# A change to a kernel

A Trainium2 kernel in raw Bass. Each change is traced through the code before it is run; then its result is given, and at the end why.

## The inputs

From the reference program:

~~~python
D_MODEL = 1024
BATCH = 1
SEQ = 512
DEPTH = 2
DEC_BATCH = 8
DEC_SEQ = 4
PAST_LEN = 2048
PAGE_SIZE = 128
SSM_GROUP = 16
N_GROUPS = D_MODEL // SSM_GROUP
SSM_STATE = 64
HEAD_DIM = 64
N_HEADS = D_MODEL // HEAD_DIM
N_KV_HEADS = 4
Q_PER_KV = N_HEADS // N_KV_HEADS
WINDOW = 128
NUM_BUCKETS = 32
MAX_DISTANCE = 128
D_FF = ((8 * D_MODEL // 3 + 127) // 128) * 128
CONV_WIDTH = 3
PLE_DIM = 256
N_A_LAYERS = DEPTH // 2
N_B_LAYERS = DEPTH - N_A_LAYERS
EPS = 1e-6
kernel_name = 'yoco_s5_swa_sink_convffn_step'
~~~

The reference program's inputs, by name, type and shape:

~~~text
x_prompt: float32 [1, 512, 1024]
x_sample: float32 [8, 4, 1024]
state_ssm_re: float32 [1, 8, 64, 64]
state_ssm_im: float32 [1, 8, 64, 64]
state_ffn_conv: float32 [2, 8, 2, 5632]
cache_k_win: float32 [8, 128, 4, 64]
cache_v_win: float32 [8, 128, 4, 64]
p_prompt: float32 [2, 1, 512, 256]
p_sample: float32 [2, 8, 4, 256]
g_mix: float32 [2, 1024]
g_ffn: float32 [2, 1024]
g_ple: float32 [2, 1024]
ssm_lam_re: float32 [1, 64, 64]
ssm_lam_im: float32 [1, 64, 64]
ssm_log_dt: float32 [1, 64]
ssm_b_re: float32 [1, 64, 64, 16]
ssm_b_im: float32 [1, 64, 64, 16]
ssm_c_re: float32 [1, 64, 16, 64]
ssm_c_im: float32 [1, 64, 16, 64]
ssm_d: float32 [1, 1024]
w_glu: float32 [1, 1024, 2048]
b_glu: float32 [1, 2048]
g_kv: float32 [1024]
w_k: float32 [1024, 256]
w_v: float32 [1024, 256]
k_norm: float32 [64]
w_q: float32 [1, 1024, 1024]
q_norm: float32 [1, 64]
sinks: float32 [1, 16]
w_o: float32 [1, 1024, 1024]
rel_bias: float32 [32, 16]
w_up: float32 [2, 1024, 5632]
conv_w: float32 [2, 3, 5632]
conv_b: float32 [2, 5632]
w_down: float32 [2, 2816, 1024]
w_ple_in: float32 [2, 256, 1024]
w_ple_gate: float32 [2, 1024, 1024]
~~~

## The kernel

This version passes the check below. Parts that the changes do not touch are left out, as marked.

~~~python
import math
from contextlib import ExitStack
import numpy as np
import concourse.bass as bass
from concourse import mybir
F32 = mybir.dt.float32
F32R = mybir.dt.float32r
I32 = mybir.dt.int32
ALU = mybir.AluOpType
ACT = mybir.ActivationFunctionType
AX_X = mybir.AxisListType.X
P = 128
D = 1024
KC = D // P
SEQ = 512
NSEQ = 8
STEPS = 4
NTOK = SEQ + NSEQ * STEPS
HT = NTOK // 2
HP = SEQ // 2
# ... lines 21 to 39 left out
NBUCK = 32
MAXD = 128
PLE = 256
SLOT = 11
# ... lines 44 to 54 left out
def constants():
    c = np.zeros((P, C_W), np.float32)
    c[:, C_ID:C_ID + P] = np.eye(P, dtype=np.float32)
    for x in range(BW):
        d = BW - P - 1 - x
        if 0 <= d <= WIN:
            half = NBUCK // 2
            if d < half:
                b = d
            else:
                f = np.log(np.float32(d) / np.float32(half)) / np.float32(math.log(MAXD / half))
                b = min(half + int(np.float32(f) * np.float32(NBUCK - half)), NBUCK - 1)
# ... lines 67 to 82 left out
        self.eng, self.sem, self.base, self.k, self.i, self.per = eng, sem, 0, 0, None, 0
# ... lines 84 to 95 left out
def build(nc, x_prompt, x_sample, state_ssm_re, state_ssm_im, state_ffn_conv, cache_k_win, cache_v_win,
# ... lines 97 to 99 left out
          y_prompt, y_sample, ssm_re_p, ssm_im_p, ssm_re_s, ssm_im_s, conv_p, conv_s,
          k_win_p, v_win_p, k_win_s, v_win_s):
    with ExitStack() as ctx:
        sems = {}
        def shared(name):
# ... lines 105 to 111 left out
                    return "norm_total", int(stage[1]) - 1
                if what == "h":
                    return "residual_added", KC * (int(stage[1]) - 1)
                return "norm_" + what, KC * ("n1", "n2", "n3", "xq", "n4", "n5").index(stage)
            if stage in ("up0", "up1"):
                return "up_" + what, FC * int(stage[2]) * (2 if what in ("tail", "last", "newest", "tap") else 1)
            if stage in ("ple0", "ple1"):
# ... lines 119 to 125 stand in the diff
                sems[name] = ctx.enter_context(nc.semaphore(name))
            return sems[name]
        def before(name):
            return shared(name)[1]
        base = (nc.sbuf_base + 31) // 32 * 32
        room = (nc.sbuf_usable_end - base) // 32 * 32
        ctx.enter_context(nc.sbuf_tensor("arena", [P, room // 4 - 8], F32))
# ... lines 133 to 141 left out
        H = perm("H", [P, KC, NTOK])
        n_at = perm.at
        NH = perm("NH", [P, KC, NTOK], F32R)
        nl_at = perm.at
        NL = perm("NL", [P, KC, NTOK], F32R)
# ... lines 147 to 149 left out
        SPL = perm("SPL", [P, 2, 2, SLOT, P], F32R)
        wk_at = perm.at
        WK = perm("WK", [P, 4, WKW])
        RSTD = perm("RSTD", [P, NTOK])
# ... lines 154 to 162 left out
        NEW = WK[:, 1, 0:NTOK]
        GATE = WK[:, 2, 0:NTOK]
        SG = WK[:, 3, 0:NTOK]
# ... lines 166 to 187 left out
        XS = nc.alloc_sbuf_tensor_at("XS", [P, CH, D], F32, offset=perm.at)
# ... lines 189 to 222 left out
        PTH = ff("PTH", [P, 2, NTOK], F32R)
        PTL = ff("PTL", [P, 2, NTOK], F32R)
        CT = ff("CT", [P, 2 * FC, 18])
        CSP = CT[:, :, 0:2 * NSEQ]
        TT = ff("TT", [P, NTOK])
# ... lines 228 to 231 left out
        YS = yst("YS", [P, 4, D])
        YSS = yst("YSS", [32, D])
        HSMP = yst("HSMP", [P, KC, 32])
# ... lines 235 to 266 left out
        ACC = ctx.enter_context(nc.psum_tensor("ACC", [P, 4, 512], F32))
        SS = ctx.enter_context(nc.psum_tensor("SS", [P, 2, 512], F32))
        MI = ctx.enter_context(nc.psum_tensor("MI", [P, 2, 512], F32))
# ... lines 270 to 283 left out
        def acc(u):
            return ACC[:, 2 * u:2 * u + 2, 0:HT]
# ... lines 286 to 332 left out
        def _(sp):
# ... lines 334 to 370 left out
            def stream(name, parts, begin=0):
                def turn(i, free):
                    for u in range(2):
                        if free:
                            sp.wait_ge(sem("split_done"), i * 2 + (strip_of(name, u) - 1))
                        todo = parts(i, u)
                        for dst, src in todo:
                            sp.dma_start(dst, src).then_inc(LOAD[u], 64 // len(todo))
# ... lines 379 to 447 left out
        def _(pool):
# ... lines 449 to 499 left out
            pool.wait_ge(sem("h_ready"), KC)
            def split(name, i, u, kt, count):
# ... lines 502 to 507 left out
                PIN.tensor_scalar(hi, RAW[:, u, 0:kt, :], 1.0, 1.0, ALU.mult, ALU.mult).then_inc(sem("high_done"), 1)
                pool.wait_ge(sem("high_done"), n + 1)
                PIN.tensor_tensor(lo, RAW[:, u, 0:kt, :], hi.bitcast(F32), ALU.subtract).then_inc(sem("split_done"), 1)
# ... lines 511 to 526 left out
            def scale(g):
                w0, w = span(g)
# ... lines 529 to 533 left out
            for name, n in order:
                kt = {"down": SLOT, "ple": KC + 2}.get(name.rstrip("01"), KC)
# ... lines 536 to 549 left out
        def _(pe):
            mm = nc.tensor.matmul
            tr = nc.tensor.transpose
            def turn(out, in_, rows):
                return tr(out, in_, IDN[0:rows, 0:rows])
# ... lines 555 to 557 left out
            mm(SS[:, 0, 64:96], SEL[:], LD2[:], start=True, stop=True).then_inc(sem("lam_turned"), 1)
            pe.wait_ge(sem("g_in"), 16)
            mm(SS[:, 1, :], SEL[:], G2[:], start=True, stop=True).then_inc(sem("g_made"), 1)
# ... lines 561 to 585 left out
            turn(ACC[:, 0, 0:V_N], VECS[:], V_N).then_inc(sem("vec_made"), 1)
# ... lines 587 to 610 left out
            def turn_b(f):
                pe.wait_ge(sem("pc_ready"), f // 4 + 1)
                pe.wait_ge(sem("uz_done"), len(XG))
                for x in range(2):
                    if f:
                        pe.wait_ge(sem("bt_done"), 2 * f + x - 1)
# ... lines 617 to 620 left out
                    last.then_inc(sem("bt_made"), 1)
# ... lines 622 to 635 left out
            def inputs(f):
                pe.wait_ge(sem("bt_done"), 2 * f + 2)
                if f:
                    pe.wait_ge(sem("v_taken"), f)
                    pe.wait_ge(sem("vsm_done"), f)
# ... lines 641 to 650 left out
            def outputs(f):
# ... lines 652 to 662 left out
                pe.wait_ge(sem("h_ready"), f + 1)
# ... lines 664 to 670 left out
                last.then_inc(sem("y_made"), 1)
            def turn_z(f):
                pe.wait_ge(sem("y_taken"), f + 1)
                if f >= 2:
                    pe.wait_ge(sem("z_split"), f - 1)
# ... lines 676 to 679 left out
                last.then_inc(sem("z_turned"), 1)
# ... lines 681 to 703 left out
            def strip(name, i, u, per=2):
                pe.wait_ge(sem("split_done"), i * per + (strip_of(name, u) + 1))
            def glu(i, between=(None, None)):
                for u in range(2):
# ... lines 708 to 711 left out
                    product(u, acc(u), KC, 0, ZH, ZL, True, True).then_inc(sem("strip_done"), 1)
            pe.wait_ge(sem("v_taken"), KC)
            pe.wait_ge(sem("vsm_done"), KC)
# ... lines 715 to 717 left out
            product(0, acc(0), 2, KC - 2, ZH, ZL, False, True, w0=KC - 2, ready="z_split").then_inc(sem("strip_done"), 1)
# ... lines 719 to 726 left out
            product(1, acc(1), KC, 0, ZH, ZL, True, True).then_inc(sem("strip_done"), 1)
# ... lines 728 to 731 left out
            mm(MI[0:16, 0, 0:BW], RB[:], OHB[:], start=True, stop=True).then_inc(sem("rb_made"), 1)
            with pe.Fori(2, KC - 1) as i:
                glu(i)
            def turn_past(l):
# ... lines 736 to 739 left out
                for c in range(2 * FC):
                    turn(MI[:, c // FC, 16 * (c % FC):16 * (c % FC) + 16], CST[:, P * c:P * c + P], 16)
                for c in range(2):
                    last = turn(MI[:, c, 16 * FC:16 * FC + 32], PST[0:32, 4, P * c:P * c + P], 32)
                last.then_inc(sem("cs_turned%d" % l), 1)
            def turn_ple(l):
                pe.wait_ge(sem("cs_done%d" % l), 1 + before("cs_done%d" % l))
                pe.wait_ge(sem("cs_low%d" % l), 1 + before("cs_low%d" % l))
                for c in range(2):
                    for b in range(4):
                        last = turn(MI[:, c, P * b:P * b + P], PST[:, b, P * c:P * c + P], P)
                last.then_inc(sem("p_made%d" % l), 1)
            glu(KC - 1, between=(turn_past, turn_ple))
            def up(l):
                name, norm = "up%d" % l, "n%d" % (1 + 3 * l)
                def one(i, s_, u, ready=None):
                    strip(name, i, u)
                    return product(u, up_acc(s_, u), KC, 0, NH, NL, True, True, ready=ready).then_inc(sem("strip_done"), 1)
# ... lines 758 to 760 left out
                one(0, 0, 0, norm + "_split")
# ... lines 762 to 764 left out
                one(0, 0, 1)
                pe.wait_ge(sem(norm + "_root"), 1 + before(norm + "_root"))
                one(1, 1, 0)
                pe.wait_ge(sem("p_done%d" % l), 1 + before("p_done%d" % l))
                one(1, 1, 1)
                with pe.Fori(1, FC // 2) as j:
                    for s_ in range(2):
                        pe.wait_ge(sem(name + "_low"), j * 2 + (s_ - 1) + before(name + "_low"))
                        one(j * 2 + s_, s_, 0)
                        pe.wait_ge(sem(name + "_prod"), j * 2 + (s_ - 1) + before(name + "_prod"))
                        one(j * 2 + s_, s_, 1)
            def down(l):
                name, norm, upn = "down%d" % l, "n%d" % (2 + 3 * l), "up%d" % l
                def turn_last(g):
# ... lines 779 to 783 left out
                    for c in range(4):
                        last = turn(MI[0:18, g % 2, P * c:P * c + P], CT[:, 4 * g + c, :], P)
                    last.then_inc(sem("ct_made%d" % l), 1)
                def one(i, v, first=False, start=False, groups=((), ())):
                    for u in range(2):
                        pe.wait_ge(sem("split_done"), i * 4 + (strip_of(name, 2 * v + u) + 1))
                        if u == 0 and not start:
                            pe.wait_ge(sem(norm + "_h"), i * 2 + (v - 1) + before(norm + "_h"))
                        last = product(u, acc(v), SLOT, SLOT * u, AH, AL, u == 0, u == 1,
                                       ready=upn + "_low" if first else None)
                        last.then_inc(sem("strip_done"), 1)
                        for g in groups[u]:
                            turn_last(g)
                pe.wait_ge(sem(upn + "_low"), FC - 1 + before(upn + "_low"))
                one(0, 0, True, True, groups=((0, 1), (2, 3)))
                one(0, 1, False, True, groups=((4, 5), (6, 7)))
                one(1, 0, groups=((8, 9), (10,)))
                one(1, 1)
                with pe.Fori(2, KC // 2) as i:
                    one(i, 0)
                    one(i, 1)
            def ple(l):
                name, norm = "ple%d" % l, "n%d" % (3 + 3 * l)
                def one(i, u, ready=None, start=False):
                    strip(name, i, u)
                    if not start:
                        pe.wait_ge(sem(norm + "_h"), i * 2 + (u - 1) + before(norm + "_h"))
                    product(u, acc(u), KC, 0, NH, NL, True, True, ready=ready)
                    if ready:
                        total("n%d" % (2 + 3 * l))
                        pe.wait_ge(sem("ct_done%d" % l), FC // 2 + before("ct_done%d" % l))
                    else:
                        pe.wait_ge(sem(name + "_in"), i * 2 + u + before(name + "_in"))
                    product(u, MI[:, :, 0:HT], 2, 0, PTH, PTL, True, True, w0=KC).then_inc(sem("strip_done"), 1)
# ... lines 818 to 823 stand in the diff
                        pe.wait_ge(sem("y_done"), m)
                    for b in range(4):
                        at_ = HT * (b // 2) + P * (b % 2)
                        last = turn(SS[:, u, P * b:P * b + P], (SQ, TT[:])[u][:, at_:at_ + P], P)
# ... lines 828 to 834 stand in the diff
                    one(i, 1)
# ... lines 836 to 845 stand in the diff
            pe.wait_ge(sem("n3_h"), KC - 1 + before("n3_h"))
            def head_sums(n):
                pe.wait_ge(sem("head_sq"), n + 1)
                for h in range(2):
                    last = mm(SS[:, h, 0:HT], BONES[:], SQ[:, HT * h:HT * h + HT], start=True, stop=True)
                last.then_inc(sem("head_summed"), 1)
            def turn_values(c):
# ... lines 853 to 857 left out
                for b in range(4):
                    last = turn(MI[:, 0, P * b:P * b + P], VT[:, c, block_at(b):block_at(b) + P], P)
                last.then_inc(sem("tok_made"), 1)
            def turn_samples():
                pe.wait_ge(sem("tok_done"), 2)
                pe.wait_ge(sem("head_done"), KC + 2)
                for c in range(2):
                    turn(MI[0:32, 0, P * c:P * c + P], KN[:, c, SEQ:NTOK], P)
                    last = turn(MI[0:32, 0, 256 + P * c:256 + P * c + P], VTS[:, c, :], P)
                last.then_inc(sem("tok_made"), 1)
            def turn_keys():
                pe.wait_ge(sem("tok_done"), 3)
                for c in range(2):
                    last = turn(MI[:, 0, P * c:P * c + P], KN[:, c, SEQ - P:SEQ], P)
                last.then_inc(sem("tok_made"), 1)
            def turn_cache(hf):
# ... lines 874 to 876 left out
                for p2 in range(2):
                    for b in range(4):
                        last = turn(MI[:, p2, P * b:P * b + P], KCS[:, b, P * p2:P * p2 + P], P)
                last.then_inc(sem("kct_made"), 1)
            for s in range(KC):
# ... lines 882 to 884 left out
                product(s % 2, acc(s % 2), KC, 0, XQH, XQL, True, True,
# ... lines 886 to 892 left out
            for s in range(3):
                pe.wait_ge(sem("split_done"), strip_of("kv", s) + 1)
                pe.wait_ge(sem("kvq_taken"), s + KC - 1)
                product(s % 2, acc(s % 2), KC, 0, NH, NL, True, True,
# ... lines 897 to 899 left out
            S = ACC[:].rearrange("p (g a) (b n) -> p g (a b) n", g=2, b=2)
            def scores(g):
                if g >= 2:
                    pe.wait_ge(sem("att_max"), 4 * (g - 1))
                if units[g] is None:
                    pe.wait_ge(sem("smp_placed"), 1)
                    for p2 in range(2):
                        for b in range(NSEQ):
                            for a in range(2):
                                rows = head_rows(a)
                                mm(S[:, g % 2, 2 * a + p2, 0:P], QM[rows, p2, b, :], KCT[rows, p2, b, :],
                                   start=b == 0, stop=b == NSEQ - 1, skip_group_check=True)
                        for a in range(2):
                            rows = head_rows(a)
                            last = mm(S[:, g % 2, 2 * a + p2, P:P + 32], QC[rows, p2, :], KN[rows, p2, SEQ:NTOK],
                                      start=True, stop=True, skip_group_check=True)
                else:
                    p2, r0, n = units[g]
                    k0, tok = span(g)[0], block_at(n)
                    for j in range(2):
                        for a in range(2):
                            rows = head_rows(a)
                            last = mm(S[:, g % 2, 2 * a + j, k0:2 * P], QN[rows, 4 * p2 + r0 + j, tok:tok + P],
                                      KN[rows, p2, P * (n - 1) + k0:P * (n + 1)], start=True, stop=True, skip_group_check=True)
                last.then_inc(sem("att_scored"), 1)
            def turn_probs(g):
# ... lines 926 to 928 left out
                for kb in range(span(g)[0] // P, 2):
                    for j in range(4):
                        n = 32 if units[g] is None and kb else P
                        last = turn(MI[0:n, kb, P * j:P * j + P], probs(g)[:, j, P * kb:P * kb + n], P)
# ... lines 933 to 969 left out
            product(1, acc(1), 6, 2, NH, NL, False, True, w0=2).then_inc(sem("strip_done"), 1)
# ... lines 971 to 984 left out
            def wo(i, u):
                strip("wo", i, u)
                pe.wait_ge(sem("n4_h"), i * 2 + (u - 1) + before("n4_h"))
                product(u, acc(u), KC, 0, XQH, XQL, True, True).then_inc(sem("strip_done"), 1)
# ... lines 989 to 996 left out
            product(0, acc(0), 2, 6, XQH, XQL, False, True, w0=6).then_inc(sem("strip_done"), 1)
            product(1, acc(1), 6, 2, XQH, XQL, False, True, w0=2).then_inc(sem("strip_done"), 1)
# ... lines 999 to 1009 left out
        def _(act):
            chain = Chain(act, sem("act_chain"))
            A = nc.scalar.activation
            def copy(out, in_, **kw):
                return A(out, in_, ACT.Copy, **kw)
# ... lines 1015 to 1017 left out
            def square(name, m, src, first=False):
# ... lines 1019 to 1021 left out
                A(SQ, src, ACT.Square).then_inc(sem(name + "_sq"), 1)
            def high_square(name, m, g0, dst, first=False):
# ... lines 1024 to 1027 left out
                A(dst[:, m, :], H[:, m, :], ACT.Copy, scale=gain).then_inc(sem(name + "_high"), 1)
                A(SQ, H[:, m, :], ACT.Square).then_inc(sem(name + "_sq"), 1)
            def root(name):
# ... lines 1031 to 1034 left out
                A(halves(RSTD[:]), SS[:, :, 0:HT], ACT.Sqrt, bias=EPSB[:], scale=1.0 / D).then_inc(sem(name + "_root"), 1)
            def high(name, of, g0, dst):
                with act.Fori(0, KC) as i:
                    act.wait_ge(sem(of + "_h"), i + 1 + before(of + "_h"))
                    A(dst[:, i, :], H[:, i, :], ACT.Copy, scale=VEC[:, bass.ds(i + g0, 1)]).then_inc(sem(name + "_high"), 1)
# ... lines 1040 to 1052 left out
            copy(GS[:], SS[:, 1, :]).then_inc(sem("g_copied"), 1)
# ... lines 1054 to 1056 left out
            for j in range(CH):
# ... lines 1058 to 1060 left out
                A(junk, XS[0:NC_, j, :], ACT.Square, accum_out=SSQ[0:NC_, j:j + 1]).then_inc(sem("x_squared"), 1)
            act.wait_ge(sem("ones_set"), 1)
            act.wait_ge(sem("x_squared"), CH)
            A(RST[0:NC_, :], SSQ[0:NC_, :], ACT.Sqrt, bias=EPSB[0:NC_, :], scale=1.0 / D).then_inc(sem("rs_root"), 1)
            for r in range(2):
                act.wait_ge(sem("c_made"), r + 1)
                copy(CA[:, r, :, 0, :], ACC[:, r, :].rearrange("p (q c) -> p q c", c=CG), scale=1.0 - 2.0 * r).then_inc(sem("c_turned"), 1)
# ... lines 1068 to 1081 left out
            for g, (h, b0, n) in enumerate(XG):
# ... lines 1083 to 1089 left out
                copy(UZ[:, b0:b0 + n, :].rearrange("p b c -> p (b c)"), MI[:, g % 2, 0:NC_ * n]).then_inc(sem("uz_done"), 1)
            act.wait_ge(sem("vec_made"), 1)
            copy(VEC[:], ACC[:, 0, 0:V_N]).then_inc(sem("vec_done"), 1)
            act.wait_ge(sem("cp_made"), 1)
            copy(CP[:].rearrange("p l v c -> p (l v c)"), ACC[:, 1, 0:352]).then_inc(sem("vec_done"), 1)
# ... lines 1095 to 1103 left out
            def turned_b(f):
                for x in range(2):
                    act.wait_ge(sem("bt_made"), 2 * f + x + 1)
                    q0 = FQ * f + 2 * x
                    copy(PC[:, q0:q0 + 2].rearrange("p q r j c -> p (q r j c)"), MI[:, x, :]).then_inc(sem("bt_done"), 1)
            def kernels(h, src):
# ... lines 1110 to 1113 left out
                copy(KKE[:, :, CH - 1:, :], src.rearrange("p (f t c) -> p f t c", f=KC // 2, c=CG)).then_inc(sem("kk_taken"), 1)
# ... lines 1115 to 1125 left out
            def samples(f):
# ... lines 1127 to 1130 left out
                last.then_inc(sem("vsm_done"), 1)
                if f >= 2:
                    act.wait_ge(sem("y_made"), f - 1)
# ... lines 1134 to 1136 left out
            def high_z(f):
                act.wait_ge(sem("z_turned"), f + 1)
# ... lines 1139 to 1144 left out
                last.then_inc(sem("z_high"), 1)
            def gelu(f):
                act.wait_ge(sem("y_made"), f + 1)
                copy(FS[:, :, FQ * f:FQ * f + FQ], HSV[:, f % 2, :, :, NU_])
                if f:
                    act.wait_ge(sem("z_turned"), f)
# ... lines 1151 to 1178 left out
            copy(VSO[:].rearrange("p r h n -> p (r h n)"), MI[:, 0, :]).then_inc(sem("fs_out"), 1)
# ... lines 1180 to 1193 left out
            def gate(i):
                act.wait_ge(sem("strip_done"), i * 2 + 1)
                act.wait_ge(sem("glu_taken1"), i)
                A(halves(SG), acc(0), ACT.Sigmoid, bias=VEC[:, bass.ds(i + (V_BGLU + KC), 1)]).then_inc(sem("glu_taken0"), 1)
            act.wait_ge(sem("strip_done"), 1)
            act.wait_ge(sem("z_split"), KC)
            A(halves(SG), acc(0), ACT.Sigmoid, bias=VEC[:, V_BGLU + KC:V_BGLU + KC + 1]).then_inc(sem("glu_taken0"), 1)
# ... lines 1201 to 1203 left out
            copy(RBR[:], MI[0:16, 0, 0:BW]).then_inc(sem("rb_done"), 1)
# ... lines 1205 to 1223 left out
            def up(l):
                name, n0, norm = "up%d" % l, first["up%d" % l], "n%d" % (1 + 3 * l)
                root(norm)
                def past(i, u):
                    copy(WK[:, u, 2 + SEQ:EXT].rearrange("p (b s) -> p b s", s=6)[:, :, 0:2],
                         CSP[:, i + FC * u, :].rearrange("p (b s) -> p b s", s=2)).then_inc(sem(name + "_last"), 1)
                def taps(i, s_, u):
# ... lines 1231 to 1233 left out
                    copy(up_conv(s_, u), E[:, 2:2 + CONV], scale=CP[:, l, 3, bass.ds(ch, 1)]).then_inc(sem(name + "_newest"), 1)
                    copy(CT[:, ch, :].rearrange("p (j s) -> p j s", s=2),
                         E[:, TAIL0:TAIL0 + 54].rearrange("p (j s) -> p j s", s=6)[:, :, 0:2]).then_inc(sem(name + "_tail"), 1)
                def body(i, s_, end=False):
                    taps(i, s_, 0)
                    act.wait_ge(sem(name + "_cg"), i + 1 + before(name + "_cg"))
                    A(WK[:, 2, 0:CONV], up_conv(s_, 0), ACT.Silu, bias=CP[:, l, 0, bass.ds(i, 1)]).then_inc(sem(name + "_silu"), 1)
# ... lines 1241 to 1244 left out
                    copy(halves(AH[:, i, :]), up_acc(s_, 0)).then_inc(sem(name + "_high"), 1)
# ... lines 1246 to 1249 left out
                with act.Fori(0, FC // 2 - 1) as j:
# ... lines 1251 to 1254 left out
            def down(l):
                norm, g0 = "n%d" % (2 + 3 * l), V_GPLE + KC * l
                def take_last(g):
# ... lines 1258 to 1262 left out
                    copy(CTO[:, b, :], MI[0:18, b, :]).then_inc(sem("ct_done%d" % l), 1)
# ... lines 1264 to 1267 left out
                def high_square(m):
# ... lines 1269 to 1271 left out
                    A(NH[:, m, :], H[:, m, :], ACT.Copy, scale=gain).then_inc(sem(norm + "_high"), 1)
                    A(SQ, H[:, m, :], ACT.Square).then_inc(sem(norm + "_sq"), 1)
# ... lines 1274 to 1281 left out
                with act.Fori(2, KC) as i:
# ... lines 1283 to 1285 left out
            def ple(l):
                name, norm, nxt, n0 = "ple%d" % l, "n%d" % (2 + 3 * l), "n%d" % (3 + 3 * l), first["ple%d" % l]
                root(norm)
                def one(m, start=False):
                    act.wait_ge(sem(name + "_raw"), m + 1 + before(name + "_raw"))
                    if not start:
                        act.wait_ge(sem(name + "_in"), m + before(name + "_in"))
                def sig(m, u):
                    A(SG, GATE, ACT.Sigmoid).then_inc(sem(name + "_sig"), 1)
                def take_result(m, u):
                    act.wait_ge(sem("y_turned"), m + 1)
                    cols = slice(P * m, P * m + P) if isinstance(m, int) else bass.ds(m * P, P)
                    copy(YS[:, :, cols], SS[:, u, :].rearrange("p (b n) -> p b n", b=4)).then_inc(sem("y_done"), 1)
                def send(i):
                    act.wait_ge(sem("y_done"), i * 2 + 2)
                    cols = slice(2 * P * i, 2 * P * i + 2 * P) if isinstance(i, int) else bass.ds(i * 2 * P, 2 * P)
                    act.dma_start(y_prompt[0].rearrange("(b p) n -> p b n", p=P)[:, :, cols], YS[:, :, cols]).then_inc(sem("y_out"), 16)
                if l == 0:
                    for m in range(KC):
                        if m:
                            high_square(nxt, m - 1, V_GMIX + KC, XQH, m == 1)
                        one(m, m == 0)
                        sig(m, m % 2)
                        act.dma_start(BIAS[COPIES * m:COPIES * m + COPIES],
                                      window(0, 16, COPIES * m, COPIES, 256).rearrange("h t s -> t h s")).then_inc(sem("bias_in"), 16)
                else:
                    one(0, True)
                    sig(0, 0)
# ... lines 1314 to 1331 stand in the diff
            act.dma_start(BM[:], consts[:, C_BM:C_BM + 32 + RQ]).then_inc(sem("snk_in"), 16)
            with nc.allow_non_contiguous_dma(reason="a few small vectors"):
                act.dma_start(SNK[:], sinks.to_broadcast([P, 16])).then_inc(sem("snk_in"), 16)
            def load_cache(hf):
                act.dma_start(KCS[:], cache_k_win[4 * hf:4 * hf + 4].rearrange("b s k d -> s b (k d)")).then_inc(sem("kc_in"), 16)
            def take_cache(hf):
                act.wait_ge(sem("kct_made"), hf + 1)
                copy(KCT[:, :, 4 * hf:4 * hf + 4, :].rearrange("p c b n -> p c (b n)"), MI[:]).then_inc(sem("kct_done"), 1)
# ... lines 1340 to 1343 left out
            high("xq", "n3", V_GKV, NH)
            act.dma_start(VCS[:], cache_v_win.rearrange("b s k d -> s b (k d)")).then_inc(sem("vc_in"), 16)
            def head_square(n):
# ... lines 1347 to 1349 left out
                A(SQ, src, ACT.Square).then_inc(sem("head_sq"), 1)
            def head_root(n):
# ... lines 1352 to 1354 left out
                A(halves(SG), SS[:, :, 0:HT], ACT.Sqrt, bias=EPSB[:], scale=1.0 / HD).then_inc(sem("head_root"), 1)
# ... lines 1356 to 1369 left out
            def take_values(c):
                act.wait_ge(sem("tok_made"), c + 1)
                copy(VTOK[:, :, P * c:P * c + P], MI[:, 0, :].rearrange("p (b n) -> p b n", b=4)).then_inc(sem("tok_done"), 1)
            def take_samples():
                act.wait_ge(sem("tok_made"), 3)
                copy(KVS[:].rearrange("p a n -> p (a n)"), MI[0:32, 0, :]).then_inc(sem("tok_done"), 1)
            def take_keys():
                act.wait_ge(sem("tok_made"), 4)
                copy(KTP[:], MI[:, 0, 0:256]).then_inc(sem("tok_done"), 1)
            take_values(0)
            head_root(KC + 1)
            def exps(g):
                w0, w = span(g)
                act.wait_ge(sem("att_neg"), g + 1)
                for j in range(4):
                    A(probs(g)[:, j, w0:w], probs(g)[:, j, w0:w], ACT.Exp, bias=SM[:, g % 3, 1, j:j + 1],
                      accum_out=SM[:, g % 3, 2, j:j + 1])
                A(SM[:, g % 3, 3, :], SM[:, g % 3, 3, :], ACT.Exp).then_inc(sem("att_exp"), 1)
            def take_turned(g):
# ... lines 1389 to 1391 left out
                if units[g] is None:
                    copy(PTR[:, g % 2, 0, :], MI[:, 0, :])
                    copy(PTR[0:32, g % 2, 1, :], MI[0:32, 1, :]).then_inc(sem("att_pt"), 1)
                else:
                    kb = span(g)[0] // P
                    copy(PTR[:, g % 2, kb:2, :], MI[:, kb:2, :]).then_inc(sem("att_pt"), 1)
# ... lines 1398 to 1407 left out
            load_ffn(1)
            high_square("n4", 0, V_GFFN + KC, NH, True)
            with act.Fori(1, KC - 2) as i:
                high_square("n4", i, V_GFFN + KC, NH)
            take_small(1)
            for m in (KC - 2, KC - 1):
                high_square("n4", m, V_GFFN + KC, NH)
# ... lines 1415 to 1425 stand in the diff
            chain = Chain(dve, sem("dve_chain"))
            link = chain.link
            T = nc.vector.tensor_tensor
            TS = nc.vector.tensor_scalar
            cp = nc.vector.tensor_copy
            def STT(out, in0, scalar, in1, op0, op1):
                return nc.vector.scalar_tensor_tensor(out=out, in0=in0, scalar=scalar, in1=in1, op0=op0, op1=op1)
# ... lines 1433 to 1438 left out
            cp(PR[:, LR:LR + 2, :].rearrange("p a q -> p (a q)"), SS[:, 0, 0:64])
            cp(pr(X0), SS[:, 0, 64:96]).then_inc(sem("lam_taken"), 1)
# ... lines 1441 to 1608 left out
            def scan(f):
# ... lines 1610 to 1612 left out
                dve.wait_ge(sem("vsm_done"), f + 1)
# ... lines 1614 to 1618 left out
                last.then_inc(sem("v_taken"), 1)
                dve.wait_ge(sem("v_taken"), f + 1)
# ... lines 1621 to 1632 left out
                T(HSV[:, par, 1, :, NSEQ + 1:NU_ + 1], V[:, 1], T2[:, 0], A_).then_inc(sem("h_ready"), 1)
                dve.wait_ge(sem("h_ready"), f + 1)
            def rest(f):
                dve.wait_ge(sem("z_high"), f + 1)
# ... lines 1637 to 1644 left out
                last.then_inc(sem("z_split"), 1)
# ... lines 1646 to 1664 left out
            def glu(i):
# ... lines 1666 to 1668 left out
                STT(halves(NEW), acc(1), bias, halves(SG), A_, M_).then_inc(sem("glu_taken1"), 1)
                dve.wait_ge(sem("glu_taken1"), i + 1)
                T(H[:, i, :], H[:, i, :], NEW, A_).then_inc(sem("n1_h"), 1)
# ... lines 1672 to 1690 left out
            def low(name, m, g0, hi, lo):
                dve.wait_ge(sem(name + "_high"), m + 1 + before(name + "_high"))
                gain = VEC[:, g0 + m:g0 + m + 1] if isinstance(m, int) else VEC[:, bass.ds(m + g0, 1)]
                STT(lo[:, m, :], H[:, m, :], gain, hi[:, m, :].bitcast(F32), M_, S_).then_inc(sem(name + "_split"), 1)
# ... lines 1695 to 1701 left out
            low("n1", KC - 1, V_GFFN, NH, NL)
            def up(l):
# ... lines 1704 to 1710 left out
                def conv(i, s_, u):
# ... lines 1712 to 1714 left out
                    T(E[:, 2:2 + SEQ].rearrange("p (h t) -> p h t", h=2), a[:, :, 0:HP], halves(RSTD[:])[:, :, 0:HP], M_)
                    T(E[:, 2 + SEQ:EXT].rearrange("p (h b s) -> p h b s", h=2, s=6)[:, :, :, 2:6],
                      a[:, :, HP:HT].rearrange("p h (b t) -> p h b t", t=STEPS),
                      halves(RSTD[:])[:, :, HP:HT].rearrange("p h (b t) -> p h b t", t=STEPS), M_).then_inc(sem(what), 1)
# ... lines 1719 to 1722 left out
                def body(i, s_):
# ... lines 1724 to 1728 left out
                    STT(out[:, :, 0:HP], C[:, 0:SEQ].rearrange("p (h t) -> p h t", h=2), bias,
# ... lines 1730 to 1732 left out
                    STT(out[:, :, HP:HT].rearrange("p h (b t) -> p h b t", t=STEPS), smp(up_conv2(s_)), bias,
# ... lines 1734 to 1739 left out
                with dve.Fori(0, FC // 2) as j:
                    body(j * 2, 0)
                    body(j * 2 + 1, 1)
            def add_chunks(stage, norm, per, g0=None):
                def two(i):
                    for u in range(2):
                        dve.wait_ge(sem("strip_done"), i * (2 * per) + (first[stage] + per * (u + 1)))
                        T(halves(H[:, i * 2 + u, :]), acc(u), halves(H[:, i * 2 + u, :]), A_).then_inc(sem(norm + "_h"), 1)
                        if g0 is not None:
                            dve.wait_ge(sem(norm + "_h"), i * 2 + (u + 1) + before(norm + "_h"))
                            low(norm, i * 2 + u, g0, NH, NL)
# ... lines 1751 to 1753 left out
                with dve.Fori(0, KC // 2 - 1) as i:
# ... lines 1755 to 1758 left out
            def ple(l):
# ... lines 1760 to 1762 left out
                def one(i, u):
                    m = i * 2 + u
                    dve.wait_ge(sem("strip_done"), m + (n0 + 1))
                    T(halves(GATE), acc(u), halves(RSTD[:]), M_).then_inc(sem(name + "_raw"), 1)
                    dve.wait_ge(sem(name + "_sig"), m + 1 + before(name + "_sig"))
                    T(halves(NEW), MI[:, :, 0:HT], halves(SG), M_).then_inc(sem(name + "_in"), 1)
                    dve.wait_ge(sem(name + "_in"), m + 1 + before(name + "_in"))
                    if l == 0:
                        T(H[:, m, :], H[:, m, :], NEW, A_).then_inc(sem(nxt + "_h"), 1)
                    else:
                        T((SQ, TT[:])[u], H[:, m, :], NEW, A_)
                        T(HSMP[:, m, :].rearrange("p (h t) -> p h t", h=2), halves(H[:, m, :])[:, :, HP:HT],
                          halves(NEW)[:, :, HP:HT], A_).then_inc(sem(nxt + "_h"), 1)
                    dve.wait_ge(sem(nxt + "_h"), m + 1 + before(nxt + "_h"))
                if l == 0:
                    link(nc.vector.memset(SQS[:], 0.0))
                with dve.Fori(0, KC // 2 - 1) as i:
                    for u in range(2):
                        one(i, u)
                        if l == 0:
                            low(nxt, i * 2 + u, V_GMIX + KC, XQH, XQL)
                            add_squares(nxt, i * 2 + u)
                one(KC // 2 - 1, 0)
# ... lines 1786 to 1792 stand in the diff
            add_chunks("down0", "n2", 2, V_GPLE)
            ple(0)
            add_squares("n3", KC - 1)
            reciprocal_root("n3")
            link(TS(VEC[:, V_QN:V_QN + 1], VEC[:, V_QN:V_QN + 1], HD ** -0.5, None, M_))
            def head(n):
                dve.wait_ge(sem("head_root"), n + 1)
                link(nc.vector.reciprocal(SG, SG))
                row, g = (QN[:, n, :], V_QN) if n < KC else (KN[:, n - KC, :], V_KN)
                STT(row, row, VEC[:, g:g + 1], SG, M_, M_).then_inc(sem("head_done"), 1)
# ... lines 1803 to 1813 left out
            def evict(s):
# ... lines 1815 to 1817 left out
                a, rs, c = acc(s % 2), halves(RSTD[:]), (s - KC) // 2
                if s < KC:
                    last = T(halves(QN[:, s, :]), a, rs, M_)
                elif s % 2 == 0:
                    T(KN[:, c, 0:SEQ].rearrange("p (h t) -> p h t", h=2), a[:, :, 0:HP], rs[:, :, 0:HP], M_)
                    last = T(KN[:, c, SEQ:NTOK].rearrange("p (h t) -> p h t", h=2), a[:, :, HP:HT], rs[:, :, HP:HT], M_)
                else:
                    T(halves(VT[:, c, :]), a, rs, M_)
                    last = T(VTS[:, c, :].rearrange("p (h t) -> p h t", h=2), a[:, :, HP:HT], rs[:, :, HP:HT], M_)
                last.then_inc(sem("kvq_taken"), 1)
            for s in range(KC + 2):
# ... lines 1829 to 1831 left out
                if 1 <= s <= 4:
                    for m in (2 * s - 2, 2 * s - 1):
                        low("xq", m, V_GKV, NH, NL)
# ... lines 1835 to 1837 left out
            S = ACC[:].rearrange("p (g a) (b n) -> p g (a b) n", g=2, b=2)
            def slots(x):
                return x.rearrange("p (a j) -> p a j", a=2)
            def maxima(g):
                w0, w = span(g)
# ... lines 1843 to 1846 left out
                for j in range(4):
                    if units[g] is None:
                        bias = SBI[:, 2 * (j % 2) + j // 2, :]
                    else:
                        p2, r0, n = units[g]
                        bias = BIAS[:, 4 * (2 * p2 + j // 2) + r0 + j % 2, w0:w]
                    nc.vector.tensor_tensor_reduce(out=probs(g)[:, j, w0:w], in0=S[:, g % 2, j, w0:w], in1=bias, scale=1.0,
# ... lines 1854 to 1867 left out
            def rest(g):
                dve.wait_ge(sem("att_out"), g + 1)
                for where, src in outputs_of(g, SS):
# ... lines 1871 to 1873 left out
                for where, src in outputs_of(g, SS):
# ... lines 1875 to 1914 left out
~~~

## The check

Each version is built for the chip and then run in the instruction-level simulator with its race detector on. The run must end, and the outputs must be finite and agree with the reference within bounds. A version can fail by a data race, a semaphore race, a deadlock, NaN or inf, wrong values, a read of memory that it has not written, or a refusal by the build. The simulator fills memory that was never written with NaN and refuses most reads of bytes that still belong to an earlier tile.

## Change 1, to the kernel above

~~~diff
--- before.py
+++ after.py
@@ -119,7 +119,12 @@
                 return "ple_" + what, KC * int(stage[3])
             if name[:-1] in ("cst_in", "ct_done", "ct_made", "cs_turned", "cs_done", "p_made", "p_high", "p_done", "cs_low"):
                 return name[:-1], {"cst_in": 48, "ct_done": FC // 2, "ct_made": FC // 2}.get(name[:-1], 1) * int(name[-1])
+            if name in HALF_SEMS:
+                return HALF_SEMS[name]
             return name, 0
+        HALF_SEMS = {"half_done": ("y_made", KC), "half_turned": ("z_turned", KC), "smp_turned": ("bt_made", 2 * KC),
+                     "half_raw": ("v_taken", KC), "half_in": ("h_ready", KC), "half_h": ("z_split", KC),
+                     "half_sig": ("bt_done", 2 * KC), "half_out": ("vsm_done", KC), "smp_out": ("z_high", KC)}
         def sem(name):
             name, _ = shared(name)
             if name not in sems:
@@ -818,6 +823,12 @@
                 pe.wait_ge(sem("n%d_h" % (2 + 3 * l)), KC - 1 + before("n%d_h" % (2 + 3 * l)))
                 one(0, 0, "n%d_split" % (2 + 3 * l), True)
                 one(0, 1, None, True)
+                def half_product(out, kt, w0, xh, xl, h):
+                    for k in range(kt):
+                        for n, (w, x) in enumerate(((0, xh), (0, xl), (1, xh))):
+                            last = mm(out, SPL[:, 1, w, w0 + k, :], x[:, k, HT * h:HT * h + HT],
+                                      start=k == 0 and n == 0, stop=k == kt - 1 and n == 2)
+                    return last
                 def turn_result(m, u, first=False):
                     pe.wait_ge(sem("n6_h"), m + 1 + before("n6_h"))
                     if not first:
@@ -828,7 +839,7 @@
                     last.then_inc(sem("y_turned"), 1)
                 if l == 1:
                     turn_result(0, 0, True)
-                with pe.Fori(1, KC // 2) as i:
+                with pe.Fori(1, KC // 2 - l) as i:
                     one(i, 0)
                     if l == 1:
                         turn_result(i * 2 - 1, 1)
@@ -836,10 +847,30 @@
                     if l == 1:
                         turn_result(i * 2, 0)
                 if l == 1:
-                    turn_result(KC - 1, 1)
-                    for m in range(KC):
+                    one(KC // 2 - 1, 0)
+                    turn_result(KC - 3, 1)
+                    strip(name, KC // 2 - 1, 1)
+                    pe.wait_ge(sem("n6_h"), KC - 2 + before("n6_h"))
+                    for h in range(2):
+                        half_product(acc(1)[:, h, :], KC, 0, NH, NL, h)
+                        if h == 0:
+                            pe.wait_ge(sem(name + "_in"), KC - 1 + before(name + "_in"))
+                        half_product(MI[:, h, 0:HT], 2, KC, PTH, PTL, h).then_inc(sem("half_done"), 1)
+                        if h == 0:
+                            turn_result(KC - 2, 0)
+                    for m in range(KC - 1):
                         last = turn(ACC[0:32, m // 4, P * (m % 4):P * (m % 4) + P], HSMP[:, m, :], P)
-                    last.then_inc(sem("y_turned"), 1)
+                        if m == 3:
+                            last.then_inc(sem("smp_turned"), 1)
+                    for h in range(2):
+                        pe.wait_ge(sem("half_h"), h + 1 + before("half_h"))
+                        if h:
+                            pe.wait_ge(sem("y_done"), KC - 1)
+                        for b in range(2):
+                            last = turn(SS[:, 1 - h, P * b:P * b + P], TT[:, HT * h + P * b:HT * h + P * b + P], P)
+                        last.then_inc(sem("half_turned"), 1)
+                    m = KC - 1
+                    turn(ACC[0:32, m // 4, P * (m % 4):P * (m % 4) + P], HSMP[:, m, :], P).then_inc(sem("smp_turned"), 1)
             up(0)
             down(0)
             ple(0)
@@ -1314,18 +1345,36 @@
                     one(1)
                     sig(1, 1)
                     take_result(0, 0)
-                    with act.Fori(1, KC // 2) as i:
+                    with act.Fori(1, KC // 2 - 1) as i:
                         for u in range(2):
                             one(i * 2 + u)
                             sig(i * 2 + u, u)
                             take_result(i * 2 + (u - 1), 1 - u)
                             if u == 0:
                                 send(i - 1)
+                    one(KC - 2)
+                    sig(KC - 2, 0)
+                    take_result(KC - 3, 1)
+                    send(KC // 2 - 2)
+                    for h in range(2):
+                        act.wait_ge(sem("half_raw"), h + 1 + before("half_raw"))
+                        if h == 0:
+                            act.wait_ge(sem(name + "_in"), KC - 1 + before(name + "_in"))
+                        A(SG[:, HT * h:HT * h + HT], GATE[:, HT * h:HT * h + HT], ACT.Sigmoid).then_inc(sem("half_sig"), 1)
+                        if h == 0:
+                            take_result(KC - 2, 0)
                 if l == 0:
                     high_square(nxt, KC - 1, V_GMIX + KC, XQH)
                 else:
-                    take_result(KC - 1, 1)
-                    send(KC // 2 - 1)
+                    act.wait_ge(sem("smp_turned"), 1 + before("smp_turned"))
+                    copy(YSS[:, 0:512], ACC[0:32, 0, :]).then_inc(sem("smp_out"), 1)
+                    act.wait_ge(sem("y_done"), KC - 1)
+                    for h in range(2):
+                        act.wait_ge(sem("half_turned"), h + 1 + before("half_turned"))
+                        copy(YS[:, 2 * h:2 * h + 2, D - P:D], SS[:, 1 - h, 0:2 * P].rearrange("p (b n) -> p b n", b=2)).then_inc(sem("half_out"), 1)
+                        act.wait_ge(sem("half_out"), h + 1 + before("half_out"))
+                        act.dma_start(y_prompt[0].rearrange("(b p) n -> p b n", p=P)[:, 2 * h:2 * h + 2, D - 2 * P:D],
+                                      YS[:, 2 * h:2 * h + 2, D - 2 * P:D]).then_inc(sem("y_out"), 16)
             act.wait_ge(sem("rows_out"), 16)
             up(0)
             down(0)
@@ -1415,11 +1464,11 @@
             up(1)
             down(1)
             ple(1)
-            act.wait_ge(sem("y_turned"), KC + 1)
-            copy(YSS[:].rearrange("p (a n) -> p a n", a=2), ACC[0:32, 0:2, :]).then_inc(sem("y_done"), 1)
-            act.wait_ge(sem("y_done"), KC + 1)
+            act.wait_ge(sem("smp_turned"), 2 + before("smp_turned"))
+            copy(YSS[:, 512:D], ACC[0:32, 1, :]).then_inc(sem("smp_out"), 1)
+            act.wait_ge(sem("smp_out"), 2 + before("smp_out"))
             store(y_sample.rearrange("b t d -> (b t) d"), YSS[:])
-            act.wait_ge(sem("y_out"), 16 * (KC // 2))
+            act.wait_ge(sem("y_out"), 16 * (KC // 2 + 1))
             act.wait_ge(sem("out"), outs[0])
         @block.vector
         def _(dve):
@@ -1786,7 +1835,20 @@
                 if l == 0:
                     low(nxt, KC - 2, V_GMIX + KC, XQH, XQL)
                     add_squares(nxt, KC - 2)
-                one(KC // 2 - 1, 1)
+                if l == 0:
+                    one(KC // 2 - 1, 1)
+                else:
+                    m = KC - 1
+                    for h in range(2):
+                        half = slice(HT * h, HT * h + HT)
+                        dve.wait_ge(sem("half_done"), h + 1 + before("half_done"))
+                        T(GATE[:, half], acc(1)[:, h, :], RSTD[:, half], M_).then_inc(sem("half_raw"), 1)
+                        dve.wait_ge(sem("half_sig"), h + 1 + before("half_sig"))
+                        T(NEW[:, half], MI[:, h, 0:HT], SG[:, half], M_).then_inc(sem("half_in"), 1)
+                        dve.wait_ge(sem("half_in"), h + 1 + before("half_in"))
+                        T(TT[:, half], H[:, m, half], NEW[:, half], A_)
+                        T(HSMP[:, m, 16 * h:16 * h + 16], H[:, m, HT * h + HP:HT * h + HT], NEW[:, HT * h + HP:HT * h + HT],
+                          A_).then_inc(sem("half_h"), 1)
                 if l == 0:
                     low(nxt, KC - 1, V_GMIX + KC, XQH, XQL)
             up(0)
~~~

### Trace

**Step 1. The hunks in order.**
- `shared`: nine half/smp names alias finished semaphores, with bases KC=8 or 2*KC=16.
- PE `ple`: adds `half_product` (SPL slot 1, ACC banks 2 and 3, MI banks 0 and 1).
- PE loop: bound becomes `KC // 2 - l`.
- PE tail for l=1: chunk 7 in two column halves of HT=272. Sample transposes go to ACC banks 0 and 1, half transposes to SS banks 1 then 0.
- ACT `ple`: shorter loop, half sigmoids, early `YSS[:, 0:512]` copy, two y_prompt DMAs.
- ACT end: second YSS half, y_out wait of 80.
- DVE: chunk 7 in halves over GATE, NEW, TT, HSMP.

**Step 2. Can an aliased semaphore have two incrementing engines or a wrong base?**
- PE increments y_made, z_turned and bt_made, and also half_done, half_turned and smp_turned.
- DVE increments v_taken, h_ready and z_split, and also half_raw, half_in and half_h.
- ACT increments bt_done, vsm_done and z_high, and also half_sig, half_out and smp_out.

So each semaphore keeps one incrementing engine. For the bases, visible waits ask v_taken, vsm_done, h_ready and z_split for KC, and `bt_done` for `2 * f + 2`, which is 16 at f=7. y_made, z_turned and z_high gain one per f. Some calling loops are left out, so their totals rest on these lines. HALF_SEMS is bound before `sem` is defined, so the closure finds it.

**Step 3. PE loop trips for l=1.** Fori(1,3):
- i=1: one(1,0), turn 1, one(1,1), turn 2.
- i=2: the same with turns 3 and 4.

Then one(3,0), turn 5, half 0, turn 6, half 1. The turns cover 0 to 6. ple(0) keeps Fori(1,4).

**Step 4. Does the chunk 7 product find its banks free?** The old wait at i=3, u=1 was `i * 2 + (u - 1)` = 6. The new one is KC-2 = 6, so chunk 5, the last user of acc(1), has been read. The old MI wait was `i * 2 + u` = 7, and the new one is KC-1 = 7 before the first MI write. `strip(name, KC // 2 - 1, 1)` covers the weights. The products are w0·xh, w0·xl, w1·xh for k=0..7, then slots 8 and 9 with PTH/PTL. start is set only at k=0, n=0, and stop at the last. Each half owns a whole bank, so its first_mm clear cannot touch the other half. While PE writes banks 3 and MI 1, DVE reads banks 2 and MI 0. No bank is shared.

**Step 5. The last strip no longer increments strip_done. Who waits?** In ple, DVE's last wait is m=6, `m + (n0 + 1)`, met by one(3,0). Chunk 7 uses half_done instead. ple1 comes last in each printed engine program, so no visible later split needs the slot. Pool's own tail is left out.

**Step 6. DVE halves.**
- h=0: half_done 9 on y_made, GATE[0:272], half_raw; half_sig 17; NEW, half_in 9 waited; TT and HSMP[7,0:16], half_h 9.
- h=1: counts 10, 10, 18, 10, 10.

GATE's earlier reader, sig(6), finished before DVE passed its `_sig` wait. NEW's earlier readers finished by the n6_h wait that ends one(3,0). Could TT still be feeding turn 5? PE issues turn 5 before half 0, and matmuls complete in program order, so half_done 9 implies it has read TT. SQ for chunk 6 is guarded likewise by turn 4 preceding one(3,0). The second half writes disjoint columns everywhere. T's TT write has no increment, but the following HSMP instruction carries one and VectorE is strict FIFO. HSMP source columns HT*h+256 to HT*h+272 are 16 wide, matching the target.

**Step 7. ACT sigmoid.** SG half 0 was last read by DVE's chunk 6 multiply, and `name + "_in"` at 7 covers it. That wait covers half 1 as well. GATE halves are ordered by half_raw 9 and 10. Sigmoid takes no bias, as before. The operands are fp32 SBUF slices, legal for ACT.

**Step 8. Is there a wait cycle?** ACT runs sig(6), take 5, send(2), half sigmoid 0, take 6, half sigmoid 1, then smp_turned. Take 5 needs PE turn 5, which needs n6_h 6 and y_done 5. Half sigmoid 0 needs half_done 1, which PE reaches on `_in` 7, and DVE gives that after sig(6). Take 6 needs turn 6: n6_h 7 and y_done 6, both already obtainable. PE's second product depends on no pending ACT item. PE reaches smp_turned 17 before waiting for half_h, so ACT's wait on it cannot close a ring. The graph drains.

**Step 9. Sample transposes.** ACC banks 0 and 1 were last read by DVE for chunk 6 raw, which precedes `_in` 7. HSMP 0..6 were complete at n6_h 7, waited for in turn 6. The increment at m=3 lets ACT read bank 0 while PE writes bank 1. Chunk 7's transpose into bank 1 waits for half_h 10, and ACT reads bank 1 only at smp_turned 18. Both 512-column copies match in shape.

**Step 10. Half transposes and SS.** Bank 1 was last read by take 5 (y_done 6), awaited in turn 6. Bank 0 was last read by take 6, covered by the y_done 7 wait at h=1. TT columns HT*h+P*b correspond to token block 2h+b, which is where YS `2 * h:2 * h + 2` puts them. half_h 9 or 10 precedes each read, and ACT waits half_turned 9 and 10. Reads of one bank run beside writes of the other.

**Step 11. Output DMAs.** Columns 768:1024 hold chunks 6 and 7. Chunk 6 was written by take 6, with `act.wait_ge(sem("y_done"), KC - 1)`, and chunk 7 is awaited by half_out. Sends 0, 1 and 2 plus two halves give 5 DMAs, or 80, equal to `16 * (KC // 2 + 1)`. That is the full total, so the Trainium skill's page "DMA: Bandwidth & Descriptors", which warns that intermediate counts on a shared semaphore say nothing about which bytes landed, is respected. The y_sample store waits smp_out 10.

**Step 12. Does the early YSS write hit a live overlay?** YSS[:, 0:512] is written after smp_turned 17. PE completion order puts that after every product, so AH, NH, PTH and SPL reads are over. TT, HSMP, YS and WK remain live. YS and HSMP share the `yst` naming with YSS and were already live beside TT. The allocator body is left out, as are the CTO placement and its store, so an overlap there cannot be settled from the page.

**Step 13. Weighing.** No printed line gives a fault. The riskiest new access is DVE writing TT for chunk 7 after turn 5. It is closed by turn_result(KC - 3, 1) preceding the half_done increment. Next is SS bank 0 reuse, closed by the y_done KC-1 wait. What remains is the unseen semaphore totals and the YSS overlay. The forecast is that the version passes.

Verdict before the run: it passes the check (chance of passing: 85 in 100).

### Result

The version passed the check. It also gave the right result on a Trainium2 chip.

## Why change 1 passed

A near version failed with a data race:

~~~text
PsumBankConflict: PSUM bank conflict (core 0): PE WRITE(SS) and the earlier Activation READ(SS) both use PSUM bank 5, partitions 0-31, and nothing orders them: the earlier instruction is Activation instruction #911 and engine PE is only synchronized with Activation instructions through #909.
Prior Instruction I-8867 : ACT Activation wait:S[z_turned]>=9 out=[dt.float32@YS_114_set+896:[[4096, 128], [1024, 2], [1, 128]]] in=[dt.float32@SS_set+512:[[1024, 128], [1, 256]], 0, 1, 0] func=ActivationFunctionType.Copy  update:S[vsm_done]++1
[cut]
~~~

From that version to this one:

~~~diff
--- before.py
+++ after.py
@@ -865,6 +865,8 @@
                     for h in range(2):
                         pe.wait_ge(sem("half_h"), h + 1 + before("half_h"))
+                        if h:
+                            pe.wait_ge(sem("y_done"), KC - 1)
                         for b in range(2):
-                            last = turn(SS[:, 1, 2 * P * h + P * b:2 * P * h + P * b + P], TT[:, HT * h + P * b:HT * h + P * b + P], P)
+                            last = turn(SS[:, 1 - h, P * b:P * b + P], TT[:, HT * h + P * b:HT * h + P * b + P], P)
                         last.then_inc(sem("half_turned"), 1)
                     m = KC - 1
@@ -1370,5 +1372,5 @@
                     for h in range(2):
                         act.wait_ge(sem("half_turned"), h + 1 + before("half_turned"))
-                        copy(YS[:, 2 * h:2 * h + 2, D - P:D], SS[:, 1, 2 * P * h:2 * P * h + 2 * P].rearrange("p (b n) -> p b n", b=2)).then_inc(sem("half_out"), 1)
+                        copy(YS[:, 2 * h:2 * h + 2, D - P:D], SS[:, 1 - h, 0:2 * P].rearrange("p (b n) -> p b n", b=2)).then_inc(sem("half_out"), 1)
                         act.wait_ge(sem("half_out"), h + 1 + before("half_out"))
                         act.dma_start(y_prompt[0].rearrange("(b p) n -> p b n", p=P)[:, 2 * h:2 * h + 2, D - 2 * P:D],
~~~

The place most easily broken is the pair of last transposes, where PE writes half 1 while ACT may still be copying half 0 out of SS. `SS[:, 1 - h, ...]` puts half 0 in SS bank 1 and half 1 in SS bank 0, so these two accesses never share a bank. Bank 1 is free for half 0, because turn_result(KC - 2, 0) already waited for y_done 6, which covers take 5. Bank 0 was last read by take 6, and `pe.wait_ge(sem("y_done"), KC - 1)` waits for that seventh take before half 1 is written.

The near version put both halves in `SS[:, 1, 2 * P * h + ...]`. Its message names the pair: a PE write to SS in bank 5 against an ACT read at `SS_set+512`, which waits for `z_turned` >= 9. That read is the half 0 copy. It waits for the half 0 transposes, and the only printed PE writes to SS after those are the half 1 transposes, so the PE write is one of them. PE's only wait there, half_h, is incremented by DVE and says nothing of that copy. Different columns do not help. The Trainium skill's PSUM page states that two engines in one bank and quadrant at once collide whatever the address, and the message applies the same rule. Both sources decide the case.

The trace in hindsight. The forecast was right. Step 10 decided it: half 0 in bank 1 after y_done 6, half 1 in bank 0 after y_done 7, with "Reads of one bank run beside writes of the other". That is the property the near version lacked. Recounted and agreeing: the aliased bases 8 and 16, half_sig 17 and 18, turns 0 to 6, and five output DMAs giving 80. Step 13 ranked the TT write first and the SS reuse second, while the near run broke in SS. Steps 2, 5 and 12 rested partly on left-out lines. The pass found no fault in the unseen semaphore totals, Pool's tail or the YSS overlay in the simulated program.

To carry over. When an output step is split into halves that one engine writes to PSUM and another copies out, check that successive halves use different banks or quadrants, or that the writer waits for the reader of the same bank and quadrant; disjoint columns are not enough.
